# A change to a kernel

A Trainium2 kernel in raw Bass. Each change is traced through the code before it is run; then its result is given, and at the end why.

## The inputs

From the reference program:

~~~python
D_MODEL = 1024
BATCH = 1
SEQ = 256
DEPTH = 1
CHUNK = 64
EPS = 1e-6
ATTN_HEAD_DIM = 64
ATTN_WIDTH = D_MODEL // 2
ATTN_HEADS = ATTN_WIDTH // ATTN_HEAD_DIM
LEFT_CHUNKS = 8
BAND = (LEFT_CHUNKS + 1) * CHUNK
REL_CLIP = 128
N_REL = 2 * REL_CLIP + 1
DN_HEAD_DIM = 128
DN_WIDTH = D_MODEL - ATTN_WIDTH
DN_HEADS = DN_WIDTH // DN_HEAD_DIM
CONV_WIDTH = 4
MIX_WIDTH = ATTN_WIDTH + DN_WIDTH
IN_PROJ_WIDTH = 3 * ATTN_WIDTH + 4 * DN_WIDTH + 2 * DN_HEADS
PEER_HEADS = 8
PEER_KEY_DIM = 256
PEER_HALF = PEER_KEY_DIM // 2
N_KEYS = 128
N_EXPERTS = N_KEYS * N_KEYS
PEER_TOPK = 16
PEER_BLOCK = 128
HG_HEADS = 8
HG_DK = 128
HG_DV = 128
HG_KEY_WIDTH = HG_HEADS * HG_DK
HG_WIDTH = HG_HEADS * HG_DV
SB_HEADS = 16
SB_DH = 64
SB_WIDTH = SB_HEADS * SB_DH
SB_BLOCK = 128
FF_HIDDEN = (8 * D_MODEL + 3 * 256 - 1) // (3 * 256) * 256
IN_SPLITS = (HG_KEY_WIDTH, HG_KEY_WIDTH, HG_WIDTH, HG_WIDTH, SB_WIDTH, SB_WIDTH, SB_WIDTH, D_MODEL, D_MODEL)
IN_WIDTH = sum(IN_SPLITS)
def setup_inputs(seed=0):
    out = dict(first_inputs(seed))
    for name, value in second_inputs(seed + 1).items():
        if name != "x":
            out[name + "_2"] = value
    return out
def setup_inputs(seed=0):
    import zlib
    import numpy as np
    out = dict(_drawn_inputs(seed))
    spreads = {}
    factors = {'norm1_gain': 5.356,
     'attn_q_gain': 8.0,
     'attn_k_gain': 8.0,
     'attn_out_gain': 23.629,
     'dn_a_log': 3.118,
     'dn_out_gain': 7.685,
     'norm2_gain': 10.959,
     'peer_query_gain': 13.057,
     'norm1_gain_2': 3.928,
     'hg_out_norm_2': 107.8,
     'sb_q_norm_2': 40.235,
     'sb_k_norm_2': 36.854,
     'norm2_gain_2': 14.806}
    for name, (base, spread) in spreads.items():
        noise = np.random.default_rng([zlib.crc32(name.encode()), seed]).standard_normal(out[name].shape)
        drawn = base * np.exp(spread * noise) if base else spread * noise
        out[name] = jnp.asarray(drawn.astype(out[name].dtype))
    for name, factor in factors.items():
        out[name] = (out[name] * factor).astype(out[name].dtype)
    return out
~~~

## The kernel

This version passes the check below. Parts that the changes do not touch are left out, as marked.

~~~python
from contextlib import ExitStack
import concourse.bass as bass
from concourse import mybir
F32 = mybir.dt.float32
F32R = mybir.dt.float32r
U32 = mybir.dt.uint32
ALU = mybir.AluOpType
ACT = mybir.ActivationFunctionType
AX = mybir.AxisListType.X
P = 128
D = 1024
KT = D // P
S = 256
# ... lines 14 to 16 left out
SLOTS = 4
# ... lines 18 to 21 left out
O_CONST = 0
O_GATE2 = 1536
O_X_HI = O_GATE2 + D
O_X_LO = O_X_HI + KT * S
# ... lines 26 to 28 left out
O_R = O_RING + SLOTS * SLOT
# ... lines 30 to 33 left out
class Stream:
    def __init__(self, ring, landed, lo_ready, turned):
        self.ring, self.landed, self.lo_ready, self.turned = ring, landed, lo_ready, turned
        self.segments, self.count, self.issued, self.units, self.mods = [], 0, 0, 0, 0
    def add(self, count, source, cols, turned=False):
        unit0 = self.mods if turned else self.units
        self.segments.append((self.count, count, source, cols, self.turned if turned else self.lo_ready,
                              2 if turned else UPC, unit0))
        self.count += count
        if turned:
            self.mods += 2 * count
        else:
            self.units += UPC * count
        return self.count - count, unit0
    def words(self, n, first, count):
        o = (n % SLOTS) * SLOT + first
        return self.ring[:, o:o + count]
    def landed_value(self, n):
        return 16 * (n // SLOTS + 1)
    def load(self, sp, n, rounds, j, seg):
        start, _, source, cols, _, _, _ = seg
        if n >= SLOTS:
            for s0, count, _, _, used, per, unit0 in self.segments:
                if s0 <= n - SLOTS < s0 + count:
                    sp.wait_ge(used, rounds * (per * SLOTS) + (unit0 + per * (n - SLOTS - s0 + 1)))
        dst = self.ring[:, (n % SLOTS) * SLOT:(n % SLOTS + 1) * SLOT].rearrange("p (k n) -> p k n", n=cols)
        sp.dma_start(dst, source(rounds, j)).then_inc(self.landed[n % SLOTS], 16)
    def issue(self, sp, upto):
        for seg in self.segments:
            start, count = seg[0], seg[1]
            lo, hi = max(self.issued, start), min(upto, start + count)
# ... lines 65 to 67 left out
            while n < hi and (n < start + SLOTS or (n - start) % SLOTS):
                self.load(sp, n, 0, n - start, seg)
                n += 1
            rounds = (hi - n) // SLOTS
            if rounds > 1:
                with sp.Fori(0, rounds) as r:
                    for j in range(SLOTS):
                        self.load(sp, n + j, r, n + j - start, seg)
                n += SLOTS * rounds
            for m in range(n, hi):
                self.load(sp, m, 0, m - start, seg)
# ... lines 79 to 92 left out
        _, k, tokens = key
        return self.piece(k)[:, k if k < 2 else (k + 2) % 4, tokens]
def build(nc, A, out):
    with ExitStack() as ctx:
# ... lines 97 to 99 left out
        ps = ctx.enter_context(nc.psum_tensor("ps", [P, 8, 512], F32))
# ... lines 101 to 128 left out
        ident = at(O_CONST, P)
# ... lines 130 to 154 left out
        x_hi, x_lo = atr(O_X_HI, KT, S), atr(O_X_LO, KT, S)
        w_hi, w_lo = ([atr(o, BUFFERS, UNIT)[:, i, :] for i in range(BUFFERS)] for o in (O_W_HI, O_W_LO))
        landed = [lasting_sem(f"landed{i}") for i in range(SLOTS)]
        hi_ready, lo_ready = lasting_sem("hi_ready"), lasting_sem("lo_ready")
        unit_used, mod_used = lasting_sem("unit_used"), lasting_sem("mod_tile_used")
        st = Stream(at(O_RING, SLOTS * SLOT), landed, lo_ready, mod_used)
# ... lines 161 to 197 left out
        n_wo = st.add(4, row_chunks(A["w_o_2"][0]), D)
        n_ffi = st.add(22, column_chunks(A["w_ffn_in_2"][0], 0), 512)
        n_ffo = st.add(11, row_chunks(A["w_ffn_out_2"][0]), D)
        def split_hi(act, n, g, u, rounds):
            if u == 0:
                act.wait_ge(landed[n % SLOTS], rounds * 16 + st.landed_value(n))
            act.wait_ge(unit_used, rounds * (UPC * SLOTS) + (g + 1))
            act.copy(w_hi[g % BUFFERS], st.words(n, u * UNIT, UNIT)).then_inc(hi_ready, 1)
        def split_lo(dve, n, g, u, rounds):
            dve.wait_ge(hi_ready, rounds * (UPC * SLOTS) + (g + 1))
            dve.tensor_tensor(w_lo[g % BUFFERS], st.words(n, u * UNIT, UNIT), w_hi[g % BUFFERS].bitcast(F32),
                              ALU.subtract).then_inc(lo_ready, 1)
        def await_unit(pe, g, rounds):
            pe.wait_ge(lo_ready, rounds * (UPC * SLOTS) + (g + 1))
# ... lines 212 to 216 left out
        def product_group(pe, c, g, rounds, kind, left, norm=None):
            for k in range(KT):
# ... lines 219 to 222 left out
                if kind == "t":
                    for tt in range(TT):
                        ts = slice(tt * P, (tt + 1) * P)
                        mm = three(pe, ps[:, c % 2 * 4 + tt, :], [a[:, k, ts] for a in left], parts,
                                   k == 0, k == KT - 1)
                else:
                    for m in range(4):
                        ms = slice(m * P, (m + 1) * P)
                        mm = three(pe, ps[:, c % 2 * 4 + m, 0:S], [w[:, ms] for w in parts],
                                   [a[:, k, :] for a in left], k == 0, k == KT - 1)
                mm.then_inc(unit_used, 1)
        def split_groups(eng, split, at_unit, seg, groups, evacuate, beside=None, done=0, last=True):
            n0, g0 = seg
            for c in range(groups):
                for u in range(KT):
# ... lines 238 to 242 left out
                    if beside:
                        beside(c, u)
            if last:
                eng.wait_ge(unit_used, used_value(g0 + KT * groups - 1))
                evacuate(groups - 1)
        def hi_groups(act, seg, groups, evacuate, done=0):
            split_groups(act, split_hi, 4, seg, groups, evacuate, done=done)
        def lo_groups(dve, seg, groups, evacuate, done=0):
            split_groups(dve, split_lo, 3, seg, groups, evacuate, done=done)
        def norm_his(act, norm, seg, early=1):
            for u in range(early):
                split_hi(act, seg[0], seg[1] + u, u, 0)
            norm.other_row(act)
            for q in range(4):
                norm.hi(act, q)
                if q + early < AHEAD:
                    split_hi(act, seg[0], seg[1] + q + early, q + early, 0)
        def norm_los(dve, norm, seg, early=1):
            norm.inverse(dve)
            for u in range(early):
                split_lo(dve, seg[0], seg[1] + u, u, 0)
            for q in range(4):
                norm.lo(dve, q)
                if q + early < AHEAD:
                    split_lo(dve, seg[0], seg[1] + q + early, q + early, 0)
        def used_value(g):
            return g + 1 + BUFFERS
        def transposes(pe, pairs):
# ... lines 271 to 276 stand in the diff
                                 rows[:, tt, k * P:(k + 1) * P])
                                for k in (2 * q, 2 * q + 1) for tt in range(TT)]).then_inc(s_t, 1)
        def turned_hi(act, s_t, s_hi, b0=0, o_hi=O_X_HI):
            for q in range(4):
                act.wait_ge(s_t, b0 + q + 1)
                act.copy(atr(o_hi, KT * S)[:, q * 512:(q + 1) * 512], ps[:, b0 + q, :]).then_inc(s_hi, 1)
        def turned_lo(dve, s_hi, s_lo, b0=0, o_hi=O_X_HI, o_lo=O_X_LO):
            for q in range(4):
                dve.wait_ge(s_hi, b0 + q + 1)
                hi, lo = (atr(o, KT * S)[:, q * 512:(q + 1) * 512] for o in (o_hi, o_lo))
                dve.tensor_tensor(lo, ps[:, b0 + q, :], hi.bitcast(F32), ALU.subtract).then_inc(s_lo, 1)
        x = at(O_R, TT, D)
        O_MODS = O_R + TT * D
        O_S = O_MODS + 6 * D
        gate1 = at(O_MODS + 2 * D, D)
        c_row = gate2
        c_wide = at(O_R + P * S + 776 + 3 * D, KT, P // 2)
        h = at(O_S + D, TT, D)
        O_P1 = O_S + 3 * D
        N_P1 = 3 * 512 + 512
        p1 = at(O_P1, TT, N_P1)
        O_BA = O_P1 + TT * N_P1
        ba = at(O_BA, TT, 8)
        w_ba = at(O_BA + 16, KT, 8)
        O_CV = O_BA + 96
        LEAD = 3
# ... lines 303 to 321 left out
        def load_fills(sp, first, last):
            for p in range(first, last):
# ... lines 324 to 328 left out
        def fill_mods(dve, first, last):
            for p in range(first, last):
# ... lines 331 to 334 left out
        def gate_sums(pe, first, last):
            pe.wait_ge(s_mod, PE_SUMS[0])
            for p in range(first, last):
# ... lines 338 to 366 left out
        class Norm:
# ... lines 368 to 379 left out
            def turn(self, pe):
                pe.wait_ge(self.s_h, TT)
                turn_rows(pe, self.rows, self.s_t, self.bank0)
            def bank(self, k):
                return ps[:, self.bank0 + k // 2, k % 2 * S:(k % 2 + 1) * S]
            def hi(self, act, q):
                act.wait_ge(self.s_t, q + 1)
                for k in (2 * q, 2 * q + 1):
                    act.activation(x_hi[:, k, :], self.bank(k), ACT.Identity, scale=self.scale[:, k:k + 1],
                                   bias=0.0 if self.shift is None else self.shift[:, k:k + 1]).then_inc(self.s_hi, 1)
            def lo(self, dve, q):
                dve.wait_ge(self.s_hi, 2 * q + 2)
                ks = (2 * q, 2 * q + 1)
                if self.shift is None:
                    for k in ks:
                        dve.scalar_tensor_tensor(out=x_lo[:, k, :], in0=self.bank(k), scalar=self.scale[:, k:k + 1],
                                                 in1=x_hi[:, k, :].bitcast(F32), op0=ALU.mult,
                                                 op1=ALU.subtract).then_inc(self.s_lo, 1)
                    return
                for k in ks:
                    dve.tensor_scalar(self.full[:, k, :], self.bank(k), self.scale[:, k:k + 1], self.shift[:, k:k + 1],
                                      ALU.mult, ALU.add).then_inc(self.s_full, 1)
                for k in ks:
                    dve.wait_ge(self.s_full, k + 1)
                    dve.tensor_tensor(x_lo[:, k, :], self.full[:, k, :], x_hi[:, k, :].bitcast(F32), ALU.subtract)\
# ... lines 405 to 407 left out
        class FirstNorm(Norm):
# ... lines 409 to 422 left out
            def parts(self, act, k):
                act.wait_ge(self.s_out, k // 2 + 1)
                act.wait_ge(self.s_col, k + 1)
                for o, s in ((x_hi, self.s_hi), (self.full, self.s_full)):
                    act.activation(o[:, k, :], self.turned[:, k, :], ACT.Identity, scale=self.scale[:, k:k + 1],
                                   bias=self.shift[:, k:k + 1]).then_inc(s, 1)
            def low_part(self, dve, k):
                dve.wait_ge(self.s_hi, k + 1)
                dve.wait_ge(self.s_full, k + 1)
                dve.tensor_tensor(x_lo[:, k, :], self.full[:, k, :], x_hi[:, k, :].bitcast(F32), ALU.subtract)\
                    .then_inc(self.s_lo, 1)
        class Turn:
            def __init__(self, tag, rows):
                self.rows = rows
                self.s_t, self.s_hi, self.s_lo = (sem(f"{tag}_{n}") for n in ("transposed", "hi", "lo"))
            def inverse(self, dve):
                pass
            def other_row(self, act):
                pass
            def turn(self, pe):
                turn_rows(pe, self.rows, self.s_t, 4)
            def pair(self, v, q):
                return v[:, 2 * q:2 * q + 2, :].rearrange("p k t -> p (k t)")
            def hi(self, act, q):
                act.wait_ge(self.s_t, q + 1)
                act.copy(self.pair(x_hi, q), ps[:, 4 + q, :]).then_inc(self.s_hi, 1)
            def lo(self, dve, q):
                dve.wait_ge(self.s_hi, q + 1)
                dve.tensor_tensor(self.pair(x_lo, q), ps[:, 4 + q, :], self.pair(x_hi, q).bitcast(F32), ALU.subtract)\
                    .then_inc(self.s_lo, 1)
            def await_k(self, pe, k):
                pe.wait_ge(self.s_lo, k // 2 + 1)
# ... lines 455 to 480 left out
        WIDE = SLOT // UNIT
# ... lines 482 to 484 left out
        with nc.Block() as block:
            n0, g0 = n_in
            @block.sync
            def _(sp):
                sp.dma_start(c_row, A["c"].to_broadcast([P, D])).then_inc(s_c, 16)
                sp.dma_start(x, A["x"][0].rearrange("(t p) d -> p t d", p=P)).then_inc(s_x, 16)
                st.issue(sp, SLOTS)
# ... lines 492 to 500 left out
                st.issue(sp, n_wout[0] + SLOTS)
            @block.gpsimd
            def _(pool):
                step = Steps(pool, s_pool)
                for m, v in ((ident, 0.0), (anti, 0.0), (ones, 1.0), (upper, 1.0), (strict_low, 1.0),
                             (strict_up, 1.0), (low, 1.0), (zeros, 0.0), (eps, EPS)):
                    step(pool.memset(m, v))
                for m, op, fill, base, pattern, mult in (
                        (ident, ALU.not_equal, 1.0, 0, -1, 1), (anti, ALU.not_equal, 1.0, -(P - 1), 1, 1),
                        (upper, ALU.is_ge, 0.0, 0, 1, -1), (strict_low, ALU.is_gt, 0.0, 0, -1, 1),
                        (strict_up, ALU.is_gt, 0.0, 0, 1, -1), (low, ALU.is_ge, 0.0, 0, -1, 1)):
                    step(pool.affine_select(out=m, in_=m, compare_op=op, fill=fill, base=base,
                                            pattern=[[pattern, P]], channel_multiplier=mult))
                pool.iota(iota, pattern=[[1, P]], base=0, channel_multiplier=0,
                          allow_small_or_imprecise_dtypes=True).then_inc(s_const, 1)
                pool.memset(conv_in[:, :, 0:LEAD], 0.0).then_inc(s_z3, 1)
                pool.wait_ge(s_ext, 1)
                pool.dma_start(rel_ext, ext).then_inc(s_ext_out, 16)
                pool.wait_ge(s_ext_out, 16)
                for blk in range(2):
                    src = bass.AP(rel_ext.tensor, 1 + P * blk, [[1, P], [384, HA], [1, P]])
                    pool.dma_start(bias_r[:, :, blk * P:(blk + 1) * P], src).then_inc(s_bias, 16)
                pool.wait_ge(s_bias, 32)
                pool.memset(bias_r[0:64, :, 0:64], NEG)
            @block.tensor
            def _(pe):
                pe.sem_inc(unit_used, BUFFERS)
                pe.wait_ge(s_const, 1)
                pe.wait_ge(s_taps, 16)
                transposes(pe, [(ps[:, 0, 0:48], taps_rows)]).then_inc(s_tap, 1)
# ... lines 531 to 537 stand in the diff
                    b0 = 2 * (c % WIDE)
                    if c >= 3:
                        for tt in range(TT):
                            mm = three(pe, ps[:, b0 + tt, :], [a[:, k, tt * P:(tt + 1) * P] for a in (x_hi, x_lo)], parts,
                                       k == 0, k == KT - 1)
                    else:
                        for m in range(4):
                            mm = three(pe, ps[:, b0 + m // 2, m % 2 * S:(m % 2 + 1) * S],
                                       [w[:, m * P:(m + 1) * P] for w in parts], [a[:, k, :] for a in (x_hi, x_lo)],
                                       k == 0 and m % 2 == 0, k == KT - 1)
                    mm.then_inc(unit_used, 1)
                pe.wait_ge(s_tapo, 1)
                pe.wait_ge(s_cwo, 1)
                pe.wait_ge(norm1.s_out, 4)
                for k in range(KT):
                    norm1.await_k(pe, k)
                    for c in range(WIDE):
                        unit(c, n_wide[k][1] + c, k)
                for c in range(WIDE, 7):
                    pe.wait_ge(s_bank_v, 1)
                    pe.wait_ge(s_bank_a, 2 * (c - WIDE) + 1)
                    for k in range(KT):
                        unit(c, g0 + KT * (c - WIDE) + k, k)
                    if c == WIDE + 1:
                        pe.wait_ge(s_bank_a, 7)
                        for k in range(KT):
                            mm = three(pe, ps[0:8, 7, 0:S], [ba_hi[:, k, :], ba_lo[:, k, :]], [x_hi[:, k, :], x_lo[:, k, :]],
# ... lines 565 to 577 left out
            def out_of(b, c):
                bank = ps[:, 2 * (c % WIDE) + b, :]
                if c < 3:
                    t = c * 4 + b * 2
                    return conv_in[:, t:t + 2, LEAD:LEAD + S], bank.rearrange("p (a t) -> p a t", t=S)
                col = 512 * ((c - WIDE) % 4)
                return p1[:, b, col:col + 512], bank
            @block.vector
            def _(dve):
                def mods(k):
                    dve.wait_ge(landed[n_ada[k] % SLOTS], st.landed_value(n_ada[k]))
# ... lines 589 to 790 left out
        with nc.Block() as block:
# ... lines 792 to 798 left out
            def _(pool):
                pool.wait_ge(s_tr, 4)
                level_masks(pool, lev, 6, s_lv, False)
                for rows, cols in ends:
                    pool.tensor_copy(unit_blocks[rows, 0, :], ident[rows, cols])
# ... lines 804 to 1070 left out
        with nc.Block() as block:
# ... lines 1072 to 1089 left out
            def _(pe):
                def blocks(bank, u, left, right):
                    for rows, _ in ends:
                        mm = pe.matmul(ps[rows, bank, u % 4 * HP:(u % 4 + 1) * HP], left[rows, :], right[rows, :],
# ... lines 1094 to 1203 left out
            def _(dve):
# ... lines 1205 to 1222 left out
                                                 op0=ALU.mult, op1=ALU.mult)
                fill_mods(dve, PE_SUMS[1] + 6, PE_SUMS[1] + 7)
                dve.wait_ge(s_y, 13)
                dve.tensor_scalar(TI_all[0:HP, :, HP:P], ps[0:HP, 2, :].rearrange("p (u t) -> p u t", t=HP), -1.0, None,
                                  ALU.mult).then_inc(s_T, 1)
                fill_mods(dve, PE_SUMS[1] + 7, PE_SUMS[1] + 9)
                dve.wait_ge(s_u, 1)
                dve.tensor_copy(vnew[:, 0:HD, :], ps[:, 0, :].rearrange("p (u t) -> p u t", t=P)).then_inc(s_ue, 1)
                dve.tensor_copy(vnew[:, HD:U, :], ps[:, 1, :].rearrange("p (u t) -> p u t", t=P)).then_inc(s_uT, 1)
                dve.wait_ge(s_uT, 1)
                o = mix[:, :, 512:1024]
                fill_mods(dve, PE_SUMS[1] + 9, TAIL_SUMS)
                dve.wait_ge(s_o, 1)
                dve.tensor_copy(o[:, 0, :], ps[:, 5, :]).then_inc(s_oe, 1)
                dve.wait_ge(s_wS, 1)
                dve.tensor_tensor(vnew[:, HD:U, :], vnew[:, HD:U, :], ps[:, 4, :].rearrange("p (u t) -> p u t", t=P),
                                  ALU.subtract).then_inc(s_vn, 1)
                dve.wait_ge(s_gz, 1)
                for tt in range(TT):
                    if tt:
                        dve.wait_ge(s_o, 2)
                        dve.tensor_copy(o[:, 1, :], ps[:, 6, :]).then_inc(s_oe, 1)
                    dve.wait_ge(s_std, tt + 1)
                    step(dve.reciprocal(tiny[:, 16 + 4 * tt:20 + 4 * tt], tiny[:, 8 + 4 * tt:12 + 4 * tt]))
                    for hd in range(HD):
# ... lines 1248 to 1254 stand in the diff
            with nc.Block() as block:
                @block.sync
                def _(sp):
                    st.issue(sp, upto)
                    if last:
                        last(sp)
                @block.tensor
                def _(pe):
                    def half(i, tt):
                        k, c = divmod(i, 2)
                        return three(pe, ps[:, 2 * tt + c, :], [a[:, k, tt * P:(tt + 1) * P] for a in left],
                                     [w[(g0 + i) % BUFFERS] for w in (w_hi, w_lo)], k == 0, k == units // 2 - 1)
                    if turn:
                        turn.turn(pe)
                    for i in range(units - 4):
                        if turn and i % 2 == 0:
                            turn.await_k(pe, i // 2)
                        await_unit(pe, g0 + i, 0)
                        if i == 0 and first:
                            pe.wait_ge(s_steps, TT)
                        half(i, 0)
                        half(i, 1).then_inc(unit_used, 1)
                    for i in range(units - 4, units):
                        if turn and i % 2 == 0:
                            turn.await_k(pe, i // 2)
                        await_unit(pe, g0 + i, 0)
                        mm = half(i, 0)
# ... lines 1282 to 1287 stand in the diff
                        norm_his(act, turn, seg)
                    for i in range(AHEAD if turn else 0, units):
                        split_hi(act, n0 + i // UPC, g0 + i, i % UPC, 0)
                    if act_after:
                        act_after(act)
                @block.vector
                def _(dve):
                    step = Steps(dve, s_steps)
                    if first:
                        first(dve, step)
                    if turn:
                        norm_los(dve, turn, seg)
                    for i in range(AHEAD if turn else 0, units):
                        split_lo(dve, n0 + i // UPC, g0 + i, i % UPC, 0)
                        if beside:
                            beside(dve, i)
                    for tt in range(TT):
                        if tt == 0:
                            dve.wait_ge(s_rows, 1)
                        else:
                            dve.wait_ge(unit_used, used_value(g0 + units - 1))
                        dve_part(dve, step, tt)
        def product_rows(tt, j=0):
            return psf[:, j * 2048 + tt * D:j * 2048 + (tt + 1) * D]
        O_TMP = O_C
        s_xsum, s_xsq = sem("x1_rows"), sem("x1_squares")
        def add_mix(dve, step, tt):
            step(dve.tensor_tensor(at(O_TMP + tt * D, D), product_rows(tt), gate1, ALU.mult))
            dve.tensor_tensor(x[:, tt, :], x[:, tt, :], at(O_TMP + tt * D, D), ALU.add).then_inc(s_xsum, 1)
        def sum_roots(act):
            load_roots(act)
            norm_roots(act, h, x, s_xsq, s_xsum)
        s_cols = sem("mods_added")
        def mods_beside_rows(dve, i):
            if i in (5, 7, 9):
                fill_mods(dve, TAIL_SUMS + (i - 5) // 2, TAIL_SUMS + (i - 3) // 2)
            elif i == 12:
                cols = mod_cols[:, 3 * KT:5 * KT]
                dve.wait_ge(s_mod, 3 * KT)
                dve.tensor_tensor(cols, cols, mod_bias[:, 3 * KT:5 * KT], ALU.add).then_inc(s_cols, 1)
            elif i == 13:
                dve.wait_ge(s_gain, 48)
                dve.wait_ge(s_cols, 1)
                dve.tensor_copy(norm_shift, mod_cols[:, 3 * KT:4 * KT])
# ... lines 1332 to 1338 stand in the diff
        acts = at(O_R, P, S)
        CLEAR = 83
        O_Q = O_R + CLEAR * S
        qT = at(O_Q - 2 * NH * S, 2 * NH, S)
        qrows = at(O_Q, TT, NH * KD)
        score = at(O_Q, TT * 2 * NH, NK)
        O_K = O_Q + TT * NH * KD
        keys = at(O_K, 2, P)
        keysT = at(O_K + 256, 2, P)
        q_gain = at(O_K + 512, KD)
        O_V = O_K + 768
        best = at(O_V, TT * 2 * NH, TOP)
        best_at = at(O_V + 512, TT * 2 * NH, TOP)
        best_ix = at(O_V + 1024, TT * 2 * NH, TOP)
        picked = at(O_V + 1536, TT * NH, TOP)
        picked_at = at(O_V + 1792, TT * NH, TOP)
        O_M = O_V + 2048
        cand = at(O_M, TT * NH, TOP * TOP)
        part_of = at(O_M + 4096, 2, P)
        part_u = at(O_M + 4352, 2, P)
        assert O_M + 4608 <= O_R + P * S
        pickT = at(O_PICKS, 3, S)
        (s_ld, s_qa, s_qv, s_sq, s_std, s_qn, s_kt, s_kto, s_t, s_tv, s_ta, s_sc, s_scv, s_sca, s_dv) = (
            sem("query_" + n) for n in (
                "params", "rows_act", "rows_dve", "squares", "std", "normed", "keys_transposed", "keysT", "transposed",
                "qT_dve", "qT_act", "scores", "scores_dve", "scores_act", "steps"))
        norm2 = Norm("norm2", h, x, norm_scale, norm_shift, at(O_P1, KT, S))
        with nc.Block() as block:
            @block.gpsimd
            def _(pool):
                nc.clear_and_free_semaphores(first_sems)
            @block.sync
            def _(sp):
                sp.dma_start(x_spill, at(O_R, TT * D)).then_inc(s_sp, 16)
                sp.dma_start(keys[:, 0, :], A["peer_sub_keys_1"][0]).then_inc(s_ld, 16)
                sp.dma_start(keys[:, 1, :], A["peer_sub_keys_2"][0]).then_inc(s_ld, 16)
                sp.dma_start(q_gain, A["peer_query_gain"].to_broadcast([P, KD])).then_inc(s_ld, 16)
                st.issue(sp, n_down[0] + SLOTS)
# ... lines 1377 to 1382 stand in the diff
                        pe.wait_ge(s_qv, c - 1)
                        pe.wait_ge(s_qa, c - 1)
                    product_group(pe, c, n_query[1] + KT * c, 0, "t", (x_hi, x_lo), norm2)
                pe.wait_ge(s_ld, 48)
                transposes(pe, [(ps[:, 6, i * P:(i + 1) * P], keys[:, i, :]) for i in range(2)]).then_inc(s_kt, 1)
                pe.wait_ge(s_qv, 3)
                pe.wait_ge(s_qa, 3)
                for b in range(8):
                    if b % 2 == 0:
                        pe.wait_ge(s_qn, b // 2 + 1)
                    if b == 4:
# ... lines 1394 to 1399 stand in the diff
                                    for u in (2 * b, 2 * b + 1) for tt in range(TT)]).then_inc(s_t, 1)
                for b in range(8):
                    if b == 0:
                        pe.wait_ge(s_tv, 4)
                        pe.wait_ge(s_ta, 4)
                    for j in range(4):
                        u = 4 * b + j
                        mm = pe.matmul(ps[:, b, j * P:(j + 1) * P], qT[:, u % 16, u // 16 * P:(u // 16 + 1) * P],
                                       keysT[:, u % 2, :], start=True, stop=True)
                    mm.then_inc(s_sc, 1)
            @block.vector
            def _(dve):
                step = Steps(dve, s_dv)
                def scale(c):
                    dve.wait_ge(s_std, c + 1)
                    inv = tiny[:, 64 + 4 * c:68 + 4 * c]
                    step(dve.reciprocal(inv, tiny[:, 32 + 4 * c:36 + 4 * c]))
                    for i in range(4):
                        tt, hd = i // 2, 2 * c + i % 2
                        v = qrows[:, tt, hd * KD:(hd + 1) * KD]
                        one = dve.scalar_tensor_tensor(out=v, in0=v, scalar=inv[:, i:i + 1], in1=q_gain,
                                                       op0=ALU.mult, op1=ALU.mult)
                    one.then_inc(s_qn, 1)
                def beside(c, u):
                    if c == 1 and u == 6:
                        dve.wait_ge(s_ld, 48)
# ... lines 1426 to 1428 left out
                split_groups(dve, split_lo, 3, n_query, 4, lambda c: dve.tensor_copy(
                    qrows[:, 0, c * 512:(c + 1) * 512], ps[:, c % 2 * 4, :]).then_inc(s_qv, 1), beside, AHEAD)
# ... lines 1431 to 1440 left out
            def _(act):
# ... lines 1442 to 1451 left out
                def beside(c, u):
# ... lines 1453 to 1455 left out
                split_groups(act, split_hi, 4, n_query, 4, lambda c: act.copy(
                    qrows[:, 1, c * 512:(c + 1) * 512], ps[:, c % 2 * 4 + 1, :]).then_inc(s_qa, 1), beside, AHEAD)
# ... lines 1458 to 1493 left out
        with nc.Block() as block:
# ... lines 1495 to 1500 left out
            def _(sp):
# ... lines 1502 to 1509 left out
                st.issue(sp, n_in2a[0] + SLOTS)
            @block.tensor
            def _(pe):
# ... lines 1513 to 1521 left out
                for c in range(DG):
                    if c >= 2:
                        pe.wait_ge(s_G, c - 1)
                    for k in range(KT):
                        u = KT * c + k
                        await_unit(pe, g0 + u, 0)
                        parts = [w[(g0 + u) % BUFFERS] for w in (w_hi, w_lo)]
                        for m in range(4):
                            ms = slice(m * P, (m + 1) * P)
                            for i, (a, b) in enumerate(((0, 0), (0, 1), (1, 0))):
                                mm = pe.matmul(ps[:, c % 2 * 2 + m // 2, m % 2 * S:(m % 2 + 1) * S], parts[a][:, ms],
                                               (x_hi, x_lo)[b][:, k, :], start=k == 0 and i == 0 and m % 2 == 0,
                                               stop=k == KT - 1 and i == 2, skip_group_check=True)
                        mm.then_inc(unit_used, 1)
                        if u == KT * GATE0 - 2:
                            pe.wait_ge(s_gn, 1)
                            transposes(pe, [(psf[:, 2048 + (i * TT + tt) * P:2048 + (i * TT + tt + 1) * P],
                                             pickT[:, i, tt * P:(tt + 1) * P])
                                            for i in range(3) for tt in range(TT)]).then_inc(s_t, 1)
                        if u in slot_of:
                            gates(slot_of[u])
                def half(i, tt):
                    tile, c = divmod(i, 2)
                    q = tile // 4
                    ts = slice(tile % 4 * S + tt * P, tile % 4 * S + (tt + 1) * P)
                    return three(pe, ps[:, 4 + 2 * tt + c, :], [v[q][:, ts] for v in (a_hi, a_lo)],
# ... lines 1548 to 1553 stand in the diff
                    half(i, 0)
                    half(i, 1).then_inc(unit_used, 1)
                    if i == 8 * 29:
                        pe.wait_ge(s_gate, 1)
                        transposes(pe, [(ps[0:KT, 0, 0:P], mod_cols[:, 5 * KT:6 * KT])]).then_inc(s_gt, 1)
                for i in range(2 * P - 4, 2 * P):
                    await_unit(pe, g1 + i, 0)
                    mm = half(i, 0)
# ... lines 1562 to 1567 stand in the diff
                    act.wait_ge(unit_used, used_value(g0 + KT * c + 7))
                    if c:
                        act.wait_ge(s_st, 16 * c)
                    act.activation(staged, psf[:, c % 2 * 1024:(c % 2 + 1) * 1024], ACT.Gelu).then_inc(s_G, 1)
                def store(c):
                    act.wait_ge(s_G, c + 1)
                    act.dma_start(act_spill[:, c * 1024:(c + 1) * 1024], staged).then_inc(s_st, 16)
                def load_acts(q):
                    if q >= 2:
                        act.wait_ge(s_al, q - 1)
                    act.dma_start(got[q % 2], act_spill[:, q * 1024:(q + 1) * 1024]).then_inc(s_rd[q % 2], 16)
                def weights_hi(q):
                    act.wait_ge(s_pr, q + 1)
                    if q >= 2:
                        act.wait_ge(unit_used, used_value(g1 + 8 * q - 9))
                    act.copy(a_hi[q], got[q % 2]).then_inc(s_ah, 1)
                def gate_out(b):
                    act.wait_ge(s_gm, b + 1)
                    act.copy(G[:, :, b * GT:(b + 1) * GT],
                             ps[:, 4 + b % 4, :].rearrange("p (t i) -> p i t", i=P)).then_inc(s_ge, 1)
                for u in range(KT * DG):
                    split_hi(act, n0 + u // UPC, g0 + u, u % UPC, 0)
                    if u % 8 == 3 and u > 8:
                        gelu(u // 8 - 1)
                    if u % 8 == 4 and u > 8:
                        store(u // 8 - 1)
# ... lines 1594 to 1753 left out
        O_W = O_P2 + TT * N_P2
# ... lines 1755 to 1781 left out
        mixed = at(O_W, TT, D)
# ... lines 1783 to 1802 left out
        with nc.Block() as block:
# ... lines 1804 to 1806 left out
            def _(sp):
# ... lines 1808 to 1811 left out
                st.issue(sp, n_sbo[0] + SLOTS)
# ... lines 1813 to 1818 left out
            def _(pe):
                def unit(v):
# ... lines 1821 to 1823 left out
                    for tt in range(TT):
                        mm = three(pe, ps[:, c % 2 * 2 + tt, :], [a[:, k, tt * P:(tt + 1) * P] for a in (x_hi, x_lo)],
                                   parts, k == 0, k == KT - 1)
                    mm.then_inc(unit_used, 1)
                def out_unit(v):
# ... lines 1829 to 1833 left out
                    for tt in range(TT):
                        mm = three(pe, ps[:, 2 * tt + c, :], [a[:, k, tt * P:(tt + 1) * P] for a in (x_hi, x_lo)],
# ... lines 1836 to 1870 left out
                def turn(j):
# ... lines 1872 to 1894 left out
                        pe.matmul(ps[:, 4 + hd, 0:S], k[:, 0:P], q, start=True, stop=True)
                        mm = pe.matmul(ps[:, 4 + hd, S:384], k[:, P:S], q[:, P:S], start=True, stop=True)
                    mm.then_inc(s_sc, 1)
                def sums(j):
                    pe.wait_ge(s_sp, j + 1)
                    pe.wait_ge(s_zc, (2, 3, 4, 4)[j])
                    if j == 3:
                        pe.wait_ge(s_hc, 3)
                    for hd in range(GH):
                        v = spl[j % 2]
                        pe.matmul(ps[:, 4 + hd, 0:S], low, v[:, hd, 0:S], start=True, stop=False)
                        pe.matmul(ps[:, 4 + hd, P:S], ones, v[:, hd, S:384], start=False, stop=True)
                        mm = pe.matmul(ps[:, 4 + hd, S:384], low, v[:, hd, S:384], start=True, stop=True)
                    mm.then_inc(s_r, 1)
                def heads(j):
                    pe.wait_ge(s_wm, j + 1)
                    if j < 2:
                        pe.wait_ge(s_ev_v, 2 * j + 6)
                        pe.wait_ge(s_ev_a, 2 * j + 6)
                    else:
                        pe.wait_ge(s_df, j + 1)
                    for tt in range(TT):
                        for hd in range(GH):
                            o = ps[:, 4, tt * GW + hd * SD:tt * GW + (hd + 1) * SD]
                            col = 4 * D + j * GW + hd * SD
                            for i in range(tt + 1):
# ... lines 1921 to 1926 stand in the diff
                        pe.wait_ge(s_bank_v, c - 1)
                        pe.wait_ge(s_bank_a, c - 1)
                    product_group(pe, c, g0 + KT * c, 0, "f", (x_hi, x_lo), norm3)
                for v in range(KT * G_V, V_H):
                    if v % KT == 0:
                        pe.wait_ge(s_bank_v, 3)
                        pe.wait_ge(s_bank_a, 3)
                    unit(v)
                    if v == KT * G_V + 3:
                        pe.wait_ge(s_bank_v, 4)
                        pe.wait_ge(s_bank_a, 4)
                        pe.wait_ge(s_par, 64)
                        transposes(pe, [(ps[:, 4, 0:16], logits)]).then_inc(s_lt, 1)
                for v in range(V_H, V_S):
                    if v % KT == 0:
                        pe.wait_ge(s_bank_a, v // KT - 1)
                    unit(v)
                    if v % KT == 1:
                        level((v - V_H) // KT)
                for v in range(V_S, V_W):
                    s = v - V_S
                    if v % KT == 0:
                        pe.wait_ge(s_bank_a, v // KT - 1)
                    unit(v)
                    if s == 0:
# ... lines 1952 to 1954 left out
                    elif s == 5:
                        turn(0)
                    elif s == 7:
                        scores(0)
                    elif s == 9:
                        turn(1)
# ... lines 1961 to 1964 left out
                    elif s == 17:
                        turn(2)
# ... lines 1967 to 1972 left out
                    elif s == 26:
                        turn(3)
# ... lines 1975 to 1978 left out
                norm_hg.turn(pe)
# ... lines 1980 to 1993 left out
            def _(dve):
# ... lines 1995 to 2048 left out
                def take(i):
                    dve.wait_ge(s_m, i + 1)
                    if i == 0:
                        dve.wait_ge(s_zero, 1)
                        step(dve.copy_predicated(sT, ident.bitcast(U32).unsqueeze(1).to_broadcast([P, 2 * HH, P]),
# ... lines 2054 to 2334 left out
                        log_part(2)
                    elif s == 29:
                        take_qk(3)
                unit(V_W)
                empty(G_END - 1)
                for q in range(4):
                    norm_hg.hi(act, q)
                    if q:
                        unit(V_W + q)
                for v in range(V_W + 4, V_END):
                    s = v - V_S
                    if s == 36:
                        size(3)
                        exp_part(3)
                        weights(2)
                    unit(v)
                    if s == 36:
                        log_part(3)
                    elif s == 44:
                        weights(3)
                act.wait_ge(s_bank_a, G_END)
                act.activation(p2[:, :, 5 * D:7 * D], p2[:, :, 5 * D:7 * D], ACT.Sigmoid).then_inc(s_sig, 1)
        def mix_hg(dve, step):
            for tt in range(TT):
                step(dve.tensor_tensor(mixed[:, tt, :], product_rows(tt), p2[:, tt, 5 * D:6 * D], ALU.mult))
        def add_sb(dve, step, tt):
# ... lines 2361 to 2371 stand in the diff
                        for i in (1, 2))
        s_ga, s_prod, s_fh, s_fl = (sem("ff_" + n) for n in ("gate", "hidden", "hidden_hi", "hidden_lo"))
        s_rows, s_res, s_out = sem("ff_out_rows_done"), sem("result"), sem("stored")
        GA = FT // 4
        FG = 2 * FT // 4
        FU = 2 * FT
        n_o, g_o = n_ffo
        with nc.Block() as block:
            @block.sync
            def _(sp):
                st.issue(sp, n_ffo[0] + 11)
                for tt in range(TT):
                    sp.wait_ge(s_res, tt + 1)
                    sp.dma_start(out[0, tt * P:(tt + 1) * P, :], x[:, tt, :]).then_inc(s_out, 16)
# ... lines 2386 to 2391 stand in the diff
                        if c - 2 <= GA:
                            pe.wait_ge(s_ga, c - 1)
                        if c - 2 >= GA:
                            pe.wait_ge(s_prod, c - 1 - GA)
                    product_group(pe, c, n_ffi[1] + KT * c, 0, "f", (x_hi, x_lo), norm4)
                def half(i, tt):
                    k, c = divmod(i, 2)
                    return three(pe, ps[:, 4 + 2 * tt + c, :], [a[:, k, tt * P:(tt + 1) * P] for a in (ff_hi, ff_lo)],
                                 [w[(g_o + i) % BUFFERS] for w in (w_hi, w_lo)], k == 0, k == FT - 1)
                def ready(i):
                    await_unit(pe, g_o + i, 0)
                    pe.wait_ge(s_fl, (i // 2 + 2) // 4 + 1)
                pe.wait_ge(s_prod, FG - 1 - GA)
                for i in range(FU - 4):
                    ready(i)
                    half(i, 0)
                    half(i, 1).then_inc(unit_used, 1)
                for i in range(FU - 4, FU):
                    ready(i)
                    mm = half(i, 0)
                mm.then_inc(s_rows, 1)
                for i in range(FU - 4, FU):
                    half(i, 1).then_inc(unit_used, 1)
            @block.scalar
            def _(act):
                def evacuate(c):
# ... lines 2418 to 2428 left out
                norm_his(act, norm4, n_ffi)
                split_groups(act, split_hi, 4, n_ffi, FG, evacuate, done=AHEAD, last=False)
# ... lines 2431 to 2435 left out
            def _(dve):
# ... lines 2437 to 2454 left out
                norm_los(dve, norm4, n_ffi)
                split_groups(dve, split_lo, 3, n_ffi, FG, evacuate, done=AHEAD, last=False)
# ... lines 2457 to 2476 left out
def kernel(**inputs):
# ... lines 2478 to 2482 left out
    for name in NAMES:
# ... lines 2484 to 2499 left out
        A[name] = nc.dram_tensor(f"in_{name}", a.shape, mybir.dt.from_np(a.dtype), kind="ExternalInput").ap()
# ... lines 2501 to 2504 left out
~~~

## The check

Each version is built for the chip and then run in the instruction-level simulator with its race detector on. The run must end, and the outputs must be finite and agree with the reference within bounds. A version can fail by a data race, a semaphore race, a deadlock, NaN or inf, wrong values, a read of memory that it has not written, or a refusal by the build. The simulator fills memory that was never written with NaN and refuses most reads of bytes that still belong to an earlier tile.

## Change 1, to the kernel above

~~~diff
--- before.py
+++ after.py
@@ -271,6 +271,9 @@
             for o, i in pairs:
                 last = pe.transpose(o, i, ident[0:i.shape[0], 0:i.shape[0]])
             return last
+        def keep_busy(pe, bank, count):
+            for _ in range(count):
+                pe.matmul(ps[:, bank, 0:P], ident, ident, start=True, stop=True)
         def turn_rows(pe, rows, s_t, b0=0):
             for q in range(4):
                 transposes(pe, [(psf[:, b0 * 512 + (k * TT + tt) * P:b0 * 512 + (k * TT + tt + 1) * P],
@@ -531,7 +534,9 @@
                 pe.wait_ge(s_csil, 1)
                 transposes(pe, [(ps[:, 1, k * 64:(k + 1) * 64], c_row[0:64, k * P:(k + 1) * P]) for k in range(KT)])\
                     .then_inc(s_cw, 1)
+                keep_busy(pe, 2, 14)
                 norm1.turn(pe)
+                keep_busy(pe, 2, 10)
                 def unit(c, g, k):
                     await_unit(pe, g, 0)
                     parts = [w[g % BUFFERS] for w in (w_hi, w_lo)]
@@ -1248,7 +1253,7 @@
                         v, z = (a[:, tt, hd * P:(hd + 1) * P] for a in (o, zsil))
                         dve.scalar_tensor_tensor(out=v, in0=v, scalar=tiny[:, 16 + 4 * tt + hd:17 + 4 * tt + hd], in1=z,
                                                  op0=ALU.mult, op1=ALU.mult)
-        def rows_stage(tag, seg, chunks, upto, left, dve_part, turn=None, act_after=None, first=None, last=None, beside=None):
+        def rows_stage(tag, seg, chunks, upto, left, dve_part, turn=None, act_after=None, first=None, last=None, beside=None, busy_after=0):
             s_steps, s_rows = sem(f"{tag}_steps"), sem(f"{tag}_rows_done")
             units = UPC * chunks
             n0, g0 = seg
@@ -1282,6 +1287,7 @@
                     mm.then_inc(s_rows, 1)
                     for i in range(units - 4, units):
                         half(i, 1).then_inc(unit_used, 1)
+                    keep_busy(pe, 4, busy_after)
                 @block.scalar
                 def _(act):
                     if turn:
@@ -1332,7 +1338,7 @@
                 dve.scalar_tensor_tensor(out=norm_scale, in0=mod_cols[:, 4 * KT:5 * KT], scalar=1.0, in1=gain_cols[:, 1, :],
                                          op0=ALU.add, op1=ALU.mult)
         rows_stage("w_out", n_wout, 4, n_query[0] + SLOTS, (x_hi, x_lo), add_mix, Turn("mix1", mix), sum_roots,
-                   beside=mods_beside_rows)
+                   beside=mods_beside_rows, busy_after=18)
         first_sems = retired()
         s_sp = sem("x_stored")
         NH, KD, NK, TOP = 8, 256, 128, 16
@@ -1377,6 +1383,7 @@
                 sp.wait_ge(s_sp, 16)
             @block.tensor
             def _(pe):
+                keep_busy(pe, 7, 6)
                 norm2.turn(pe)
                 for c in range(4):
                     if c >= 2:
@@ -1394,6 +1401,8 @@
                         pe.wait_ge(s_qv, 4)
                         pe.wait_ge(s_qa, 4)
                     if b == 6:
+                        keep_busy(pe, 7, 8)
+                        pe.wait_ge(s_qn, 4)
                         pe.wait_ge(s_kto, 1)
                     transposes(pe, [(ps[:, b, (u % 2) * S + tt * P:(u % 2) * S + (tt + 1) * P],
                                      qrows[:, tt, u * P:(u + 1) * P])
@@ -1548,6 +1557,8 @@
                                  [w[(g1 + i) % BUFFERS] for w in (w_hi, w_lo)], tile == 0, tile == P - 1)
                 pe.wait_ge(s_ge, NB4)
                 for i in range(2 * P - 4):
+                    if i == 8:
+                        keep_busy(pe, 1, 8)
                     if i % 8 == 0:
                         pe.wait_ge(s_al, i // 8 + 1)
                     await_unit(pe, g1 + i, 0)
@@ -1562,6 +1573,7 @@
                 mm.then_inc(s_rows, 1)
                 for i in range(2 * P - 4, 2 * P):
                     half(i, 1).then_inc(unit_used, 1)
+                keep_busy(pe, 1, 18)
             @block.scalar
             def _(act):
                 def gelu(c):
@@ -1921,6 +1933,7 @@
                                 c = S if i else tt * P
                                 mm = pe.matmul(o, zT[j % 2][:, hd, c:c + P], p2[:, i, col:col + SD], start=i == 0, stop=i == tt)
                     mm.then_inc(s_h, 1)
+                keep_busy(pe, 7, 6)
                 norm3.turn(pe)
                 for c in range(G_V):
                     if c >= 2:
@@ -2361,11 +2374,11 @@
             step(dve.tensor_tensor(at(O_W + 2048, D), product_rows(tt), p2[:, tt, 6 * D:7 * D], ALU.mult))
             step(dve.tensor_tensor(mixed[:, tt, :], mixed[:, tt, :], at(O_W + 2048, D), ALU.add))
         rows_stage("w_sb", n_sbo, 4, n_wo[0] + SLOTS, (x_hi, x_lo), add_sb, Turn("heads", p2[:, :, 2 * D:3 * D]),
-                   first=mix_hg)
+                   first=mix_hg, busy_after=12)
         s_xsum, s_xsq = sem("x3_rows"), sem("x3_squares")
         def add_wo(dve, step, tt):
             dve.tensor_tensor(x[:, tt, :], x[:, tt, :], product_rows(tt), ALU.add).then_inc(s_xsum, 1)
-        rows_stage("w_o", n_wo, 4, n_ffi[0] + SLOTS, (x_hi, x_lo), add_wo, Turn("mixed_rows", mixed), sum_roots)
+        rows_stage("w_o", n_wo, 4, n_ffi[0] + SLOTS, (x_hi, x_lo), add_wo, Turn("mixed_rows", mixed), sum_roots, busy_after=12)
         norm4 = Norm("norm2_2", h, x, gain_cols[:, 3, :])
         ff = at(O_F, FT, S)
         ff_hi, ff_lo = (Pieces([atr(O_F + i * FT * S + t * S, min(t + 2, 4), S) for t in (0,) + tuple(range(2, FT, 4))])
@@ -2386,6 +2399,7 @@
                 sp.wait_ge(s_out, 16 * TT)
             @block.tensor
             def _(pe):
+                keep_busy(pe, 7, 6)
                 norm4.turn(pe)
                 for c in range(FG):
                     if c >= 2:
~~~

### Trace

1. The hunks in order.
- `keep_busy(pe, bank, count)`: `count` matmuls of `ident` by `ident` into `ps[:, bank, 0:P]`, `start=True, stop=True`, no increment.
- First block: 14 matmuls into bank 2 before `norm1.turn(pe)`, 10 after.
- `rows_stage`: new argument `busy_after=0`, and `keep_busy(pe, 4, busy_after)` after the last halves.
- "w_out" passes 18.
- Query block: 6 into bank 7 before `norm2.turn`; at `b == 6`, 8 into bank 7 and an extra `s_qn >= 4`.
- Expert block: 8 into bank 1 at `i == 8`, 18 into bank 1 at the end.
- 6 into bank 7 before `norm3.turn`.
- "w_sb" and "w_o" pass 12.
- 6 into bank 7 before `norm4.turn`.

2. Is the new instruction legal? `ident = at(O_CONST, P)` is [128,128] fp32 in SBUF on both sides, and the output is 128 fp32 columns, 512 bytes inside one 2 KiB bank. Stationary and moving operands may be the same bytes, since both are only read. The name `keep_busy` is defined in `build` before every use. The first call stands after `pe.wait_ge(s_const, 1)`, which the pool's final `iota` increments after the stepped `affine_select`s that finish `ident`. Every later stage transposes through `ident` after the added matmuls or in the same block, so its bytes remain live there.

3. What can each call damage? The Trainium skill's page "PSUM — Partial Sum Buffer" says that a `first_mm` clears written bits over the whole 2 KiB bank in the quadrants written, and that a matmul meeting a ScalarE or VectorE access in the same bank and quadrant is a collision. Thus each target bank needs three properties: no open accumulation group, no reader in flight, and no result still to be read in the columns that the filler writes. PE matmuls complete in program order, so a later PE write from the same row tile to the same bank needs no wait for the earlier one.

4. First block, first call. PE has written bank 0 (`ps[:, 0, 0:48]`) and bank 1 (8 pieces of 64 columns, the full 512). Readers awaiting `s_tap` and `s_cw` concern banks 0 and 1. Bank 2 has no earlier printed writer, and no group is open.

5. First block, second call: does `norm1.turn` use bank 2? It fills four banks from `self.bank0`, and both constructors are left out (368–379, 409–422). Banks 0 and 1 are occupied, so the start is one of 2, 3, 4. For the base class, query group 0 accumulates in banks 0 and 1 while `norm2.hi` and `norm2.lo` still read their banks, and feed-forward group 0 uses banks 0 to 3 beside `norm4`. The base value must therefore be 4 in those uses. `Turn` also names 4. `norm1` itself stays unprinted; with 4, its banks are 4–7 and bank 2 is apart. A start of 2 would be the bad case, and nothing printed suggests it.

6. After that call the units start with `b0 = 2 * (c % WIDE)`. `rows_stage` has `k = i // 2` over KT = 8 and 4 chunks, so UPC is 4 and WIDE is 4. Unit c=1 writes banks 2 and 3, with `k == 0 and m % 2 == 0` starting each bank. The filler precedes it on PE, so the group starts cleanly.

7. `rows_stage`, bank 4. Units are 16; `half` writes `2 * tt + c`, banks 0–3. `Turn` places its transposes in 4–7, and ACT and DVE read bank 4 at q=0. Are they finished? At i=0 PE waits `s_lo >= 1`, at i=8 (k=4) `s_lo >= 3`, at i=14 (k=7) `s_lo >= 4`. DVE increments `s_lo` on the subtraction reading `ps[:, 4 + q, :]`, after `s_hi` from ACT's copy of the same bank. Thus all readers have completed by i=14, before the filler.

8. Meanwhile DVE runs `dve_part` after `s_rows` or `unit_used`. `product_rows(tt)` is `psf[:, tt * D:(tt + 1) * D]`: columns 0–2047, banks 0–3. `mix_hg` reads these too, before i=0. The filler sits in columns 2048–2175. `sum_roots` works on `h` and `x` in SBUF. The three calls with 18, 12 and 12 all pass a `Turn`; zero makes an empty loop. The bodies of `fill_mods` are left out, but its calls are given no bank by PE in this block.

9. Query block, bank 7 before the turn. The filler now precedes `pe.wait_ge(self.s_h, TT)`, so that wait no longer protects bank 7. Preceding block readers are on banks 0–3 (w_out). Readers in still older blocks rest on the block boundary. That boundary must order all engines: `nc.clear_and_free_semaphores(first_sems)` opens this block on the pool without any wait, which would itself be a semaphore race otherwise. The turn then overwrites bank 7 in PE order.

10. Query block, `b == 6`. Bank 7's norm readers ended before group 0's k=7 through `norm2`'s await. The groups write banks 0, 1, 4, 5; keys go to bank 6; transposes for b=0..5 wrote banks 0–5. Bank 7 is first transposed into at b=7, later on PE, so no reader of it exists here. The added `s_qn >= 4` repeats `b // 2 + 1 = 4` just waited for; `one.then_inc(s_qn, 1)` happens for c = 0..3, which reaches 4 without help from this point of PE. No cycle appears.

11. Expert block at `i == 8`. Does a gelu still read bank 1? `gelu(c)` reads `psf[:, c % 2 * 1024:...]`: even c reads banks 0 and 1. `acts` is 128·256 = 32768 columns and each c covers 1024, so c runs to 31. Group 31 waited only `s_G >= 30`, which covers gelu 0–29. gelu(30) reads banks 0–1 and is the suspect.

12. ACT issues gelu(30) at u = 251 and `store(30)` at u = 252, which first waits `s_G >= 31`, the completion of gelu(30). The splits of g1 units come later on ACT, after u = 255. PE at i=7 has passed `await_unit(pe, g1 + 7, 0)`, whose `lo_ready` count needs the matching `hi_ready`. So gelu(30) is complete. gelu(31) reads banks 2 and 3. Missing `s_al >= 2` before the filler matters not, as that guards the activations in SBUF.

13. The accumulators in that phase are `4 + 2 * tt + c`, banks 4–7, so the fillers clear nothing open. The transpose at i = 8·29 goes to bank 0, whose reader stays in bank 0. The final 18 into bank 1 run beside reads of rows in banks 4–7. Gate copies also read 4–7. The DVE side is left out, but PE gives bank 1 no new contents.

14. `norm3`: the preceding expert rows were read in banks 4–7, bank 7 included, and the filler stands ahead of the `s_h` wait. This is more exposed than step 9, and rests on the same block boundary, with 1803 opening a new `nc.Block()`. Before it in PE's program are definitions; lines 1813–1818 are partly unseen. `norm4` follows `w_o`, whose readers are in 0–3 and whose turn readers of bank 7 were awaited by PE (`s_lo >= 4`).

15. Deadlock and counts. No increment is added, so `unit_used`, `lo_ready` and `s_rows` keep their values; the fillers wait for nothing. The last fillers before a block end are followed in those banks by PE writes before any printed reader.

16. Weighing. No fault was met. The riskiest new accesses are bank 1 at `i == 8`, closed by `act.wait_ge(s_G, c + 1)` in `store` followed through the split chain to `await_unit`, and bank 7 before `norm3.turn`, closed by the block boundary. The remaining doubt is `norm1`'s unprinted bank. The forecast is that the version passes.

Verdict before the run: it passes the check (chance of passing: 90 in 100).

### Result

The version passed the check. It also gave the right result on a Trainium2 chip.

## Why change 1 passed

A near version failed with a data race:

~~~text
PsumBankConflict: PSUM bank conflict (core 0): PE WRITE(ps) and the earlier DVE READ(ps) both use PSUM bank 0, partitions 0-31, and nothing orders them: the earlier instruction is DVE instruction #2088 and engine PE is only synchronized with DVE instructions through #2087.
Prior Instruction I-16352 : DVE TensorTensor out=[dt.float32@mem_set+20480:[[37248, 128], [1, 1024]]] in=[dt.float32@ps_set:[[4096, 128], [1, 1024]], dt.float32@mem_set+11264:[[37248, 128], [1, 1024]]] op=AluOpType.mult  update:S[w_sb_steps]++1
[cut]
~~~

From that version to this one:

~~~diff
--- before.py
+++ after.py
@@ -1254,5 +1254,5 @@
                         dve.scalar_tensor_tensor(out=v, in0=v, scalar=tiny[:, 16 + 4 * tt + hd:17 + 4 * tt + hd], in1=z,
                                                  op0=ALU.mult, op1=ALU.mult)
-        def rows_stage(tag, seg, chunks, upto, left, dve_part, turn=None, act_after=None, first=None, last=None, beside=None, busy_turned=0, busy_after=0):
+        def rows_stage(tag, seg, chunks, upto, left, dve_part, turn=None, act_after=None, first=None, last=None, beside=None, busy_after=0):
             s_steps, s_rows = sem(f"{tag}_steps"), sem(f"{tag}_rows_done")
             units = UPC * chunks
@@ -1272,5 +1272,4 @@
                     if turn:
                         turn.turn(pe)
-                    keep_busy(pe, 0, busy_turned)
                     for i in range(units - 4):
                         if turn and i % 2 == 0:
@@ -2376,5 +2375,5 @@
             step(dve.tensor_tensor(mixed[:, tt, :], mixed[:, tt, :], at(O_W + 2048, D), ALU.add))
         rows_stage("w_sb", n_sbo, 4, n_wo[0] + SLOTS, (x_hi, x_lo), add_sb, Turn("heads", p2[:, :, 2 * D:3 * D]),
-                   first=mix_hg, busy_turned=6, busy_after=12)
+                   first=mix_hg, busy_after=12)
         s_xsum, s_xsq = sem("x3_rows"), sem("x3_squares")
         def add_wo(dve, step, tt):
~~~

It could most easily have broken at the "w_sb" call of `rows_stage`, whose `first=mix_hg` makes DVE read `product_rows(tt)`, banks 0 to 3, when the block starts. PE writes there only after `pe.wait_ge(s_steps, TT)` at `i == 0`. This version puts nothing of its own into those banks before that wait. Its filler is `keep_busy(pe, 4, busy_after)`, after the last halves. Bank 4's readers are the `q = 0` copy on ACT and subtraction on DVE of `Turn`, which PE awaited through `s_lo`.

The near version had `keep_busy(pe, 0, busy_turned)` between `turn.turn(pe)` and the unit loop, with `busy_turned=6` for "w_sb". The message names a PE write against DVE instruction #2088, a multiply reading 1024 columns from the start of `ps` and updating `w_sb_steps`. That is the `tt = 0` step of `mix_hg`, over banks 0 and 1. PE was synchronized only through #2087, since the wait on `s_steps` stood later. The printed part of the message does not name the PE instruction, but the diff takes out only these fillers, and the version without them passes.

The deciding rule is in the message and in the PSUM page: two engines on one bank and quadrant need an order, even if the product is never used.

The trace in hindsight. The forecast was right. Step 8 decided it: it placed the `mix_hg` reads in banks 0 to 3 and the filler in bank 4, with step 7 closing bank 4's own readers.

Step 9 is false in "Preceding block readers are on banks 0–3 (w_out)". `Turn("mix1", mix)` also reads `ps[:, 4 + q, :]`, banks 4 to 7, bank 7 at q = 3. PE's `s_lo >= 4`, first waited at i = 12, closes those reads.

Step 5 inferred `norm1`'s bank from left-out constructors. Steps 9 and 14 guessed that the block boundary orders all engines, and step 12 took the ACT order after u = 255 from left-out lines. The pass settles these doubts only for the simulator's checks; the correct chip run proves no ordering.

To carry over. When filler matmuls with an unused result are added, check each target PSUM bank for readers on other engines at that exact place in PE's program. A wait that guards the bank's next real write, such as `s_steps` at `i == 0`, does not cover a filler placed before it.
